# A change to a kernel

A Trainium2 kernel in raw Bass. Each change is traced through the code before it is run; then its result is given, and at the end why.

## The inputs

From the reference program:

~~~python
D_MODEL = 1024
BATCH = 1
SEQ = 256
DEPTH = 4
N_MIXERS = 3
BLOCK = 128
N_BUCKETS = 32
MAX_DISTANCE = 128
N_BIAS_CH = 16
DA_HEADS = 8
DA_QK_DIM = 64
DA_V_DIM = 2 * DA_QK_DIM
SB_HEADS = 16
SB_DIM = D_MODEL // SB_HEADS
SW_Q_HEADS = 16
SW_KV_HEADS = 4
SW_DIM = 64
SW_WINDOW = 128
D_FF = 2752
CONV_W = 3
EPS = 1e-6
NEG = -1e30
N_A = (DEPTH + 2) // 3
N_B = (DEPTH + 1) // 3
N_C = DEPTH // 3
DEPTH_2 = 1
PLE_DIM = 256
D_POOL = 512
POOL_WINDOWS = (2, 4, 8, 16)
N_POOL_GROUPS = len(POOL_WINDOWS)
POOL_GROUP = D_POOL // N_POOL_GROUPS
D_ATTN = D_MODEL - D_POOL
N_HEADS = 8
HEAD_DIM = D_ATTN // N_HEADS
MOBA_BLOCK = 256
MOBA_TOPK = 3
Q_CHUNK = 32
NUM_BUCKETS = 32
D_FF_2 = 2816
CONV_WIDTH = 3
D_IN = D_POOL + 3 * D_ATTN
_drawn_inputs = setup_inputs
def setup_inputs(seed=0):
    out = dict(first_inputs(seed))
    for name, value in second_inputs(seed + 1).items():
        if name != "x":
            out[name + "_2"] = value
    return out
def setup_inputs(seed=0):
    import zlib
    import numpy as np
    out = dict(_drawn_inputs(seed))
    spreads = {}
    factors = {'sw_sinks': 4.085, 'conv_b_2': 5.066}
    for name, (base, spread) in spreads.items():
        noise = np.random.default_rng([zlib.crc32(name.encode()), seed]).standard_normal(out[name].shape)
        drawn = base * np.exp(spread * noise) if base else spread * noise
        out[name] = __import__('jax').numpy.asarray(drawn.astype(out[name].dtype))
    for name, factor in factors.items():
        out[name] = (out[name] * factor).astype(out[name].dtype)
    return out
~~~

## The kernel

This version passes the check below. Parts that the changes do not touch are left out, as marked.

~~~python
from contextlib import ExitStack
import numpy as np
import concourse.bass as bass
import concourse.mybir as mybir
from concourse.alu_op_type import AluOpType as ALU
F32 = mybir.dt.float32
F32R = mybir.dt.float32r
ACT = mybir.ActivationFunctionType
P = 128
S = 256
QB = 128
D = 1024
DT = D // P
FT = 22
RING = 3
# ... lines 16 to 49 left out
def build(nc, xT, w_std, w_down, w_gate, params, consts, lam, onehot, tables, pT, out):
    ctx = ExitStack()
    with ctx:
        def sb(name, shape, dt=F32):
            return ctx.enter_context(nc.sbuf_tensor(name, shape, dt))
        def sem(name):
            return ctx.enter_context(nc.semaphore(name))
# ... lines 57 to 71 left out
        tmp = sb("tmp", [P, 12, S])
# ... lines 73 to 79 left out
        prob = tmp[:, 0:6, :].rearrange("p a b -> p (a b)").rearrange("p (h m c) -> p h m c", h=2, m=2)
        probT = tmp[:, 6:12, :].rearrange("p a b -> p (a b)").rearrange("p (h m c) -> p h m c", h=2, m=2)
        hf = tmp[:, 4:12, :]
        cgate, cval = tmp[:, 0:3, :], tmp[:, 3:6, :]
        banks = [ctx.enter_context(nc.psum_tensor(f"bank{b}", [P, 2 * S], F32)) for b in range(8)]
        pj = banks[0:3]
        val_bank = banks[3:6]
        sc = banks[3:5]
        tp = banks[5:7]
# ... lines 89 to 94 left out
        used = sem("used")
        bank_free = sem("bank_free")
# ... lines 97 to 118 left out
        h_lo_odd = sem("h_lo_odd")
        conv_init = sem("conv_init")
        conv_part = sem("conv_part")
        gated = sem("gated")
        prod_done = sem("prod_done")
        act_hi_done = sem("act_hi_done")
        act_free = sem("act_free")
        pad_zero = sem("pad_zero")
        bias_in = [sem(f"bias_in{b}") for b in range(2)]
        scores_done = sem("scores_done")
        scores_taken = sem("scores_taken")
        dve_step = sem("dve_step")
        nmax_ready = sem("nmax_ready")
        sink_shift = sem("sink_shift")
        exp_done = sem("exp_done")
        probs_done = sem("probs_done")
        trans_done = sem("trans_done")
        probT_done = sem("probT_done")
        pv_done = sem("pv_done")
        head_out = sem("head_out")
        head_sq = sem("head_sq")
        head_stat = sem("head_stat")
        head_rstd = sem("head_rstd")
        head_norm = sem("head_norm")
        mix_hi = sem("mix_hi")
        mix_lo = sem("mix_lo")
        log_done = sem("log_done")
        sp_done = sem("sp_done")
        sp_masked = sem("sp_masked")
        cum_done = sem("cum_done")
        a_exp = sem("a_exp")
        a_masked = sem("a_masked")
        pool_hi = sem("pool_hi")
        pooled = sem("pooled")
        vec_psum = sem("vec_psum")
        vec_sb = sem("vec_sb")
        vec_out = sem("vec_out")
        tab_in = sem("tab_in")
# ... lines 157 to 162 stand in the diff
        vec_dram = nc.dram_tensor("vec_dram", (3, 16, NVEC), F32, kind="Internal")
        def param(name, k=0, width=1):
            at = PARAM[name] + k
            return par[:, bass.ds(at, width)] if not isinstance(at, int) else par[:, at:at + width]
        def gain_of(app, k):
            if app >= 8:
                return param(("mix_pre", "ffn_pre")[app - 8], k)
            return param(("attn_norm", "ffn_norm")[app % 2], app // 2 * DT + k)
        def first_scaled_count(ffn, v):
            return 2 * ffn + v + 1
        def raw_count(app, k):
            return (app - 1) * DT + k + 1
        def raw_engine(app, k):
            if app >= 8:
                return int(k not in ((1, 4), (1, 3, 5))[app - 8])
            return int(k >= 6 or (app % 2 and k % 2))
        def raw_lo_count(app, k):
# ... lines 180 to 185 stand in the diff
        added = parts = 0
        for name, singles in ([("x", False)]
                              + [(f"{k}{l}", k == "down") for l in range(4) for k in ("wo", "down")]
                              + [("final", False), ("wo4", False), ("res_a", False), ("down4", True)]):
            SUMS[name] = (added, parts, len(SUMS))
            added, parts = added + (7 if singles else 5), parts + (8 if singles else 5)
        def is_single(name):
            return name[0:4] == "down"
        def sum_part(name, j):
            if is_single(name):
                return (j, j + 1), (0, S), j % 2
            if j < 3:
                return (2 * j, 2 * j + 2), (0, 2 * S), j % 2
            return (j + 3, j + 4), ((j - 3) * S, (j - 2) * S), 1
        block = ctx.enter_context(nc.Block())
        @block.sync
        def _(sp):
            for n in range(2):
                a, b = n * DT // 2, (n + 1) * DT // 2
                sp.dma_start(x[:, a:b, :], xT[:, a:b, :]).then_inc(x_in[n], 16)
            sp.dma_start(cst[:, :], consts).then_inc(consts_in, 16)
            source = {STD: w_std, DOWN: w_down, GATE: w_gate}
            seen = {STD: 0, DOWN: 0, GATE: 0}
            def load(c, slot, width, row, wait=True):
                if wait:
                    sp.wait_ge(lo_ready, c - RING + 1)
                sp.dma_start(w_raw[:, slot, 0:width], source[width][row]).then_inc(arrived[slot], 16)
            c = 0
            while c < CHUNKS:
                width = SIZES[c]
                n = 1
                while c + n < CHUNKS and SIZES[c + n] == width:
                    n += 1
                row = seen[width]
                k = 0
                if c == 0:
                    for k in range(RING):
                        load(k, k, width, k, wait=False)
                        if k == 0:
                            sp.dma_start(par[:, :], params).then_inc(setup_in, 16)
                    k = RING
                turns = (n - k) // RING
                if turns > 1:
                    with sp.Fori(0, turns) as i:
                        for j in range(RING):
                            load(i * RING + (c + k + j), slot_of(c, k + j), width, i * RING + (row + k + j))
                    k += turns * RING
                while k < n:
                    load(c + k, slot_of(c, k), width, row + k)
# ... lines 235 to 244 stand in the diff
                act.wait_ge(arrived[slot], turn * 16 + 16)
                act.copy(w_hi[:, slot, 0:width], w_raw[:, slot, 0:width]).then_inc(hi_ready, 1)
            def split_hi_halves(c0):
                n = c0 + RING
                act.wait_ge(used, c0 + 1)
                act.wait_ge(arrived[n % RING], n // RING * 16 + 16)
                for a, signal in ((0, half_hi), (STD // 2, hi_ready)):
                    act.copy(w_hi[:, n % RING, a:a + STD // 2], w_raw[:, n % RING, a:a + STD // 2])\
                       .then_inc(signal, 1)
            def next_split(c0, k, i=None):
                n = c0 + k + RING
                if i is None and n >= CHUNKS:
                    return
                shift = 0 if i is None else i * RING
                act.wait_ge(used, shift + (c0 + k + 1))
                turn = n // RING if i is None else i + n // RING
                split_hi(shift + n, n % RING, SIZES[n], turn)
            def squares(name, j, source=None):
                (a, b), (to, end), n = sum_part(name, j)
                busy = max(j - 1, 0) if is_single(name) else (0, 0, 1, 3, 0)[j]
                if busy:
                    act.wait_ge(acc_done, SUMS[name][0] + busy)
                if source is None:
                    source = x[:, a:b, :].rearrange("p a b -> p (a b)")
                act.activation(sq[:, n, to:end], source, ACT.Square).then_inc(sq_ready, 1)
            chained = [0]
            def chain(ins):
                chained[0] += 1
                ins.then_inc(chain_a, 1)
                act.wait_ge(chain_a, chained[0])
            def rms(norm):
                act.wait_ge(stat_done, norm + 1)
                chain(act.activation(rstd[:, :], ov[:, 0:S], ACT.Ln, bias=odd[:, 7:8], scale=1.0 / D))
                act.activation(rstd[:, :], rstd[:, :], ACT.Exp, scale=-0.5).then_inc(rstd_done, 1)
            def split_h(app):
                for k in range(DT):
                    act.wait_ge(hf_done, app * DT + k + 1)
                    if app and k < DT - 1:
                        act.wait_ge(raw_used, raw_count(app, k) - (app - 1))
                    elif app:
                        act.wait_ge(used, first_chunk[app] + 1)
# ... lines 286 to 291 left out
            def exps(s_half, slot, sink):
# ... lines 293 to 296 left out
                for m in range(2):
                    for qb, (a, b) in enumerate(((0, QB), (QB, CAUSAL))):
# ... lines 299 to 303 left out
            def copy_probT(s_half, slot, maps):
                act.wait_ge(trans_done, s_half + 1)
                for m in range(maps):
                    last = act.copy(probT[:, slot, m, :], tp[m][:, 0:CAUSAL])
# ... lines 308 to 316 left out
            def head_rms(d_half, slot):
                act.wait_ge(head_stat, d_half + 1)
                act.activation(u_sb[:, 2 + slot, :], tp[1][:, 0:S], ACT.Ln, bias=odd[:, 7:8],
# ... lines 320 to 326 left out
            def evac_qk(c, slot, to):
                act.wait_ge(used, c + 1)
                act.mul(proj[:, 2 * to, :], pj[slot][:, 0:S], 0.125)
                act.copy(proj[:, 2 * to + 1, :], pj[slot][:, S:2 * S]).then_inc(bank_free, 1)
            def evac_v(c, slot, half):
                act.wait_ge(used, c + 1)
                if half is not None:
                    act.wait_ge(pv_done, half + 1)
                act.copy(vtok[:, :, :], pj[slot][:, :].rearrange("p (b f) -> p b f", b=2)).then_inc(bank_free, 1)
# ... lines 336 to 351 left out
            for kind, c0, n in STAGES:
                if kind in ("da", "sb", "sw", "mix"):
# ... lines 354 to 364 left out
                    if kind == "mix":
                        for k in range(2):
                            if k:
                                act.wait_ge(bank_free, RING + c0 + 1)
                                act.wait_ge(used, c0 + k + 1)
                                act.copy(u_sb[:, 2 * k:2 * k + 2, :].rearrange("p a b -> p (a b)"),
                                         pj[slot_of(c0, k)][:, :]).then_inc(bank_free, 1)
# ... lines 372 to 374 left out
                    if kind in ("da", "mix"):
# ... lines 376 to 378 left out
                        def group(i, more):
# ... lines 380 to 388 left out
                            if not more and not da:
                                act.wait_ge(used, at + 1)
                                for g in range(4):
                                    bank = pj[slot_of(g0, g // 2 * 2)]
# ... lines 393 to 438 left out
                    elif kind == "sb":
                        def logs(b, slot):
                            act.wait_ge(scores_done, b + (half + slot + 1))
                            for m in range(2):
                                act.activation(prob[:, slot, m, :], (sc, tp)[slot][m][:, 0:CAUSAL], ACT.Abs)\
# ... lines 444 to 452 left out
                        def a_exps(b, slot):
                            act.wait_ge(cum_done, b + slot + 1)
                            bank = (sc, tp)[slot]
# ... lines 456 to 490 left out
                    else:
                        def evac_q(c, pair):
                            act.wait_ge(used, c + 1)
                            act.mul(proj[:, 2 * pair:2 * pair + 2, :].rearrange("p a b -> p (a b)"),
                                    pj[c % RING][:, :], 0.125).then_inc(bank_free, 1)
                        act.wait_ge(bank_free, RING + c0 + 1)
                        next_split(c0, 0)
                        act.wait_ge(used, c0 + 2)
                        act.copy(u_sb[:, 0:2, :].rearrange("p a b -> p (a b)"), pj[slot_of(c0, 1)][:, :])\
# ... lines 500 to 518 left out
                elif kind == "wo":
                    name = f"wo{layer}"
                    last_bank = val_bank[slot_of(c0, 3)]
                    def squared(k):
# ... lines 523 to 531 left out
                        else:
                            act.wait_ge(used, c0 + min(k, 3) + 1)
                        (a, b), _, _ = sum_part(name, k)
                        source = (last_bank[:, 0:S] if k == 4 else
                                  pj[slot_of(c0, k)][:, 0:(b - a) * S])
                        squares(name, k, source)
                        done = act.copy(tmp[:, a:b, :].rearrange("p a b -> p (a b)"), source)
# ... lines 539 to 574 left out
                elif kind == "up":
                    convs = 2 if ffn < 4 else 1
                    def half_step(j, c, slot):
                        act.wait_ge(used, c + 1)
                        act.wait_ge(act_free, j + ffn * FT + 1)
                        at = j * 8 + PARAM["conv"] + ffn * FT * 8
                        act.activation(cgate[:, slot, :], pj[slot][:, 0:S], ACT.Identity, bias=par[:, at + 3:at + 4],
# ... lines 582 to 586 left out
                    def step(j, c, slot, split):
# ... lines 588 to 591 left out
                        act.wait_ge(used, c + 1)
                        act.wait_ge(act_free, n_ + 1)
                        for v in range(convs):
                            bank, to = ((pj, cgate), (val_bank, cval))[v]
# ... lines 596 to 614 left out
                                 lambda: next_split(c0, k, i))
                    for j in range(turns * RING + 1, n):
                        step(j, c0 + j, slot_of(c0, j), lambda: next_split(c0, j))
                    ffn += 1
                elif kind == "down":
                    load_tables(EXP_AND_LN)
                    name = f"down{layer}"
                    for k in range(DT):
                        if layer < 4:
                            act.wait_ge(bank_free, RING + c0 + k + 1)
                            squares(name, k)
                            if layer < 3:
                                raw_high(app, k)
                        else:
                            act.wait_ge(used, c0 + k + 1)
                            squares(name, k, pj[slot_of(c0, k)][:, 0:S])
                            act.copy(tmp[:, k, :], pj[slot_of(c0, k)][:, 0:S]).then_inc(bank_free, 1)
                        if k < DT - 1:
                            next_split(c0, k)
                    if layer == 3:
                        rms(SUMS[name][2])
                        postponed.append((c0, DT - 1))
                        for j in range(5):
                            for k in range(*sum_part("final", j)[0]):
                                act.wait_ge(x_ready, k + 1)
                                raw_high(app, k)
                            squares("final", j)
                        prev = "final"
                    elif layer == 4:
                        act.wait_ge(p_in, 16)
                        act.copy(act_hi[:, 0:2, :], u_sb[:, 0:2, :]).then_inc(p_hi, 1)
                        rms(SUMS[name][2])
                        for k in range(DT):
                            act.wait_ge(hf_done, app * DT + k + 1)
                            act.copy(h_hi[:, k, :], x[:, k, :]).then_inc(h_hi_done, 1)
                        next_split(c0, DT - 1)
                    else:
                        prev = name
# ... lines 653 to 663 stand in the diff
            def wait_step():
                dve.wait_ge(dve_step, steps[0])
            def split_lo(c, slot, width):
                dve.wait_ge(hi_ready, c + 1)
                dve.tensor_tensor(w_lo[:, slot, 0:width], w_raw[:, slot, 0:width],
                                  w_hi[:, slot, 0:width].bitcast(F32), ALU.subtract).then_inc(lo_ready, 1)
            def split_lo_halves(c0, layer):
                n = c0 + RING
                for a, wanted, count, signal in ((0, half_hi, layer + 1, half_lo),
                                                 (STD // 2, hi_ready, n + 1, lo_ready)):
                    part = slice(a, a + STD // 2)
                    dve.wait_ge(wanted, count)
                    dve.tensor_tensor(w_lo[:, n % RING, part], w_raw[:, n % RING, part],
                                      w_hi[:, n % RING, part].bitcast(F32), ALU.subtract).then_inc(signal, 1)
            def next_split(c0, k, i=None):
                n = c0 + k + RING
                if i is None and n >= CHUNKS:
                    return
                split_lo(n if i is None else i * RING + n, n % RING, SIZES[n])
            def add_squares(name, j):
                n = sum_part(name, j)[2]
                total = acc[:, 0:S]
                dve.wait_ge(sq_ready, SUMS[name][1] + j + 1)
                if is_single(name):
                    terms = [(total, sq[:, n, 0:S])]
                    before = j
                else:
                    terms = [(total, sq[:, n, 0:S]), (total, sq[:, n, S:2 * S])]
                    before = max(2 * j - 1, 0)
                    if j == 0:
                        terms = [(sq[:, n, 0:S], sq[:, n, S:2 * S])]
                for k, (a, b) in enumerate(terms):
                    if SUMS[name][0] + before + k:
                        dve.wait_ge(acc_done, SUMS[name][0] + before + k)
                    if j == 0 and is_single(name):
                        dve.tensor_copy(total, b).then_inc(acc_done, 1)
                    else:
                        dve.tensor_tensor(total, a, b, ALU.add).then_inc(acc_done, 1)
            def normalise(app, norm):
# ... lines 703 to 707 left out
                for k in range(DT):
                    dve.scalar_tensor_tensor(hf[:, k, :], x[:, k, :], gain_of(app, k), rstd[:, :],
                                             ALU.mult, ALU.mult).then_inc(hf_done, 1)
# ... lines 711 to 713 left out
            def raw_low(app, k):
                dve.wait_ge(raw_hi, raw_count(app, k))
                dve.scalar_tensor_tensor(h_lo[:, k, :], x[:, k, :], gain_of(app, k), h_hi[:, k, :].bitcast(F32),
                                         ALU.mult, ALU.subtract).then_inc(raw_lo[1], 1)
            def scaled_first(c, to, factors):
                dve.wait_ge(used, c + 1)
                for t, factor in enumerate(factors):
                    last = dve.scalar_tensor_tensor(to[:, t, :], pj[c % RING][:, t * S:t * S + S], factor,
                                                    rstd[:, :], ALU.mult, ALU.mult)
                last.then_inc(bank_free, 1)
            def take_scores(half, s_half, turn, slot, sink):
# ... lines 725 to 727 left out
                for m in range(2):
                    table = (act_hi, act_lo)[m]
                    for qb, (a, b, keys) in enumerate(((0, QB, QB), (QB, CAUSAL, S))):
# ... lines 731 to 737 left out
                if sink is None:
                    dve.tensor_scalar(small[:, slot, 1, :], small[:, slot, 0, :], -1.0, None, ALU.mult)\
                       .then_inc(nmax_ready, 1)
                else:
# ... lines 742 to 746 left out
                    dve.tensor_scalar(small[:, slot, 1, :], small[:, slot, 0, :], -1.0, None, ALU.mult)\
# ... lines 748 to 750 left out
            def divide(s_half, slot, sink, base, lam_col=None):
# ... lines 752 to 762 left out
                if lam_col is None:
                    for m in range(2):
                        for qb, (a, b) in enumerate(spans):
                            n = 2 * m + qb
                            last = dve.tensor_scalar(prob[:, slot, m, a:b], prob[:, slot, m, a:b],
                                                     small[:, slot, 3, n:n + 1], None, ALU.mult)
                else:
                    step(dve.tensor_scalar(small[:, slot, 4, 0:2], small[:, slot, 3, 2:4], lam_col, None, ALU.mult))
                    for qb, (a, b) in enumerate(spans):
                        ins = dve.tensor_scalar(prob[:, slot, 1, a:b], prob[:, slot, 1, a:b],
                                                small[:, slot, 4, qb:qb + 1], None, ALU.mult)
                    step(ins)
                    for qb, (a, b) in enumerate(spans):
                        last = dve.scalar_tensor_tensor(prob[:, slot, 0, a:b], prob[:, slot, 0, a:b],
                                                        small[:, slot, 3, qb:qb + 1], prob[:, slot, 1, a:b],
                                                        ALU.mult, ALU.add)
                last.then_inc(probs_done, 1)
                return done
            def add_normed(gain, signal, after=None):
                def scaled(k):
                    dve.scalar_tensor_tensor(tmp[:, k, :], tmp[:, k, :], param(gain, k),
                                             rstd[:, :], ALU.mult, ALU.mult).then_inc(dve_step, 1)
                    steps[0] += 1
                scaled(0)
                for k in range(DT):
# ... lines 788 to 790 left out
                    dve.tensor_tensor(x[:, k, :], x[:, k, :], tmp[:, k, :], ALU.add).then_inc(signal, 1)
# ... lines 792 to 797 left out
            def head_normed(d_half, slot, da_layer):
                dve.wait_ge(head_rstd, d_half * 2 + 2)
                dve.scalar_tensor_tensor(u_sb[:, slot, :], u_sb[:, slot, :], odd[:, 4 + da_layer:5 + da_layer],
                                         u_sb[:, 2 + slot, :], ALU.mult, ALU.mult).then_inc(head_norm, 1)
# ... lines 802 to 805 left out
            for b, free in enumerate([bank_free] * RING + [act_free] * RING):
# ... lines 807 to 814 left out
            def first_layer():
# ... lines 816 to 819 left out
                for l in range(2):
                    for a in range(2):
                        dve.tensor_tensor_reduce(tmp[:, 0, 64 * (2 * l + a):64 * (2 * l + a) + 64],
                                                 lam_sb[:, l, 128 * a:128 * a + 64],
                                                 lam_sb[:, l, 128 * a + 64:128 * a + 128], 1.0, 0.0,
                                                 ALU.mult, ALU.add, odd[:, 2 * l + a:2 * l + a + 1])\
# ... lines 826 to 831 left out
                for l in range(2):
                    dve.tensor_tensor(odd[:, 2 * l:2 * l + 1], odd[:, 2 * l + 1:2 * l + 2], odd[:, 2 * l:2 * l + 1],
                                      ALU.subtract).then_inc(dve_step, 1)
                    dve.tensor_scalar(odd[:, 4 + l:5 + l], param("subln", l), 1.0 - lambda_init(3 * l), None,
                                      ALU.mult).then_inc(dve_step, 1)
# ... lines 837 to 858 left out
            for kind, c0, n in STAGES:
                if kind in ("da", "sb", "sw", "mix"):
# ... lines 861 to 877 left out
                    if kind in ("da", "mix"):
# ... lines 879 to 883 left out
                        def group(i, more):
# ... lines 885 to 895 left out
                            if not more and not da:
                                dve.wait_ge(pool_hi, 4)
                                for g in range(4):
                                    bank = pj[slot_of(g0, g // 2 * 2)]
                                    last = dve.scalar_tensor_tensor(act_lo[:, g, :], bank[:, g % 2 * S:g % 2 * S + S],
                                                                    param("pool_scale", g),
                                                                    act_hi[:, g, :].bitcast(F32),
                                                                    ALU.mult, ALU.subtract)
# ... lines 904 to 933 left out
                    elif kind == "sb":
                        def softplus(b, slot):
                            for m in range(2):
                                bank = (sc, tp)[slot]
# ... lines 938 to 980 left out
                elif kind == "wo":
                    name = f"wo{layer}"
                    def added_to_x(k):
# ... lines 984 to 987 left out
                        else:
                            dve.wait_ge(used, c0 + min(k, 3) + 1)
                        (a, b), _, _ = sum_part(name, k)
                        xk = x[:, a:b, :].rearrange("p a b -> p (a b)")
                        bank = val_bank[slot_of(c0, 3)] if k == 4 else pj[slot_of(c0, k)]
                        dve.tensor_tensor(xk, bank[:, 0:(b - a) * S], xk, ALU.add)\
# ... lines 994 to 1021 left out
                elif kind == "up":
                    def half_step(j, c, slot):
                        at = j * 8 + PARAM["conv"] + ffn * FT * 8
                        dve.wait_ge(conv_init, (j + ffn * FT) * 2 + 2)
                        dve.scalar_tensor_tensor(cgate[:, slot, 1:S], pj[slot][:, 0:S - 1], par[:, at + 1:at + 2],
                                                 cgate[:, slot, 1:S], ALU.mult, ALU.add).then_inc(conv_part, 3)
                        dve.wait_ge(conv_part, (j + ffn * FT) * 3 + 3)
                        dve.scalar_tensor_tensor(cgate[:, slot, 2:S], pj[slot][:, 0:S - 2], par[:, at:at + 1],
                                                 cgate[:, slot, 2:S], ALU.mult, ALU.add).then_inc(bank_free, 1)
                        next_split(c, 0)
                        dve.wait_ge(gated, j + ffn * FT + 1)
                        dve.tensor_tensor(cval[0:HALF, slot, :], cgate[0:HALF, slot, :], cval[0:HALF, slot, :],
                                          ALU.mult).then_inc(prod_done, 1)
                    def step(j, c, slot, split):
# ... lines 1036 to 1044 left out
                        if first:
                            dve.wait_ge(used, c + 1)
                            for v, bank in enumerate((pj, val_bank)):
                                dve.tensor_tensor(u_sb[:, v, :], bank[slot][:, 0:S], rstd[:, :],
                                                  ALU.mult).then_inc(first_scaled, 1)
                        def source(v):
                            return u_sb[:, v, :] if first else (pj, val_bank)[v][slot][:, 0:S]
                        def tap(v, lag):
                            to = (cgate, cval)[v]
                            return dve.scalar_tensor_tensor(
                                to[:, slot, lag:S], source(v)[:, 0:S - lag],
                                par[:, bass.ds(at + (4 * v + 2 - lag), 1)], to[:, slot, lag:S],
                                ALU.mult, ALU.add)
# ... lines 1058 to 1067 left out
                        if convs == 2:
                            dve.wait_ge(bank_free, c + (RING + 1))
                            dve.tensor_tensor(cval[:, slot, :], cgate[:, slot, :], cval[:, slot, :],
                                              ALU.mult).then_inc(prod_done, 1)
                        else:
                            dve.tensor_tensor(cval[:, slot, :], source(1), cgate[:, slot, :],
                                              ALU.mult).then_inc(bank_free, 1)
# ... lines 1075 to 1083 left out
                elif kind == "down":
                    name = f"down{layer}"
                    for k in range(DT):
                        if layer < 4:
                            dve.wait_ge(used, c0 + k + 1)
                            dve.tensor_tensor(x[:, k, :], pj[slot_of(c0, k)][:, 0:S], x[:, k, :], ALU.add)\
                               .then_inc(x_main, 1)
                            dve.wait_ge(x_main, layer * DT + k + 1)
                            dve.tensor_tensor(x[:, k, :], pj[slot_of(c0, k)][:, S:2 * S], x[:, k, :], ALU.add)\
                               .then_inc(bank_free, 1)
                        if k < DT - 1:
                            add_squares(name, k)
                        if layer < 3 and raw_engine(app, k):
                            raw_low(app, k)
                        if k < DT - 1:
                            next_split(c0, k)
                    if layer == 3:
                        dve.wait_ge(rstd_done, SUMS[name][2] + 1)
                        for k in range(DT):
                            dve.scalar_tensor_tensor(x[:, k, :], x[:, k, :], param("final_norm", k),
                                                     rstd[:, :], ALU.mult, ALU.mult).then_inc(x_ready, 1)
                            sum_behind("final", k)
                        postponed.append((c0, DT - 1))
                        prev = "final"
                    elif layer == 4:
                        dve.wait_ge(p_hi, 1)
                        dve.tensor_tensor(act_lo[:, 0:2, :], u_sb[:, 0:2, :], act_hi[:, 0:2, :].bitcast(F32),
                                          ALU.subtract).then_inc(p_lo, 1)
                        dve.wait_ge(rstd_done, SUMS[name][2] + 1)
                        def low(k):
                            if k % 2:
                                dve.wait_ge(h_hi_done, app * DT + k)
                                dve.tensor_tensor(h_lo[:, k - 1, :], x[:, k - 1, :],
                                                  h_hi[:, k - 1, :].bitcast(F32),
                                                  ALU.subtract).then_inc(h_lo_even, 1)
                        add_normed("ffn_post", hf_done, low)
                        next_split(c0, DT - 1)
                    else:
                        prev = name
# ... lines 1123 to 1135 stand in the diff
            def bias_dma(table, s, slot, pair, free=True):
                if free:
                    pool.wait_ge(scores_taken, s - 1)
                for m, to in enumerate((act_hi, act_lo)):
                    src = bass.AP(tensor=vec_dram, offset=pair * (2 * NVEC) + (table * 16 + m) * NVEC,
                                  ap=[[1, P], [1, S]])
                    pool.dma_start(to[:, 8 + slot, :].bitcast(F32), src).then_inc(bias_in[slot], 16)
            def low_odd(app, source):
                for k in range(1, DT, 2):
                    pool.wait_ge(h_hi_done, app * DT + k + 1)
                    pool.tensor_tensor(h_lo[:, k, :], source[:, k, :], h_hi[:, k, :].bitcast(F32),
                                       ALU.subtract).then_inc(h_lo_odd, 1)
            products = [0]
            def raw_low(app):
                for k in range(DT):
                    if raw_engine(app, k):
                        continue
                    pool.wait_ge(raw_hi, raw_count(app, k))
                    products[0] += 1
                    pool.tensor_scalar(proj[:, k % 4, :], x[:, k, :], gain_of(app, k), None, ALU.mult)\
                        .then_inc(xg_done, 1)
                    pool.wait_ge(xg_done, products[0])
                    pool.tensor_tensor(h_lo[:, k, :], proj[:, k % 4, :], h_hi[:, k, :].bitcast(F32),
                                       ALU.subtract).then_inc(raw_lo[0], 1)
            own = [0]
            def step(ins):
                own[0] += 1
                ins.then_inc(pooled, 1)
                pool.wait_ge(pooled, own[0])
            for t in range(2):
                pool.dma_start(u_sb[0:33, 2 * t:2 * t + 2, :].rearrange("p a b -> p (a b)")[:, 0:NVEC], onehot[t])\
                    .then_inc(tab_in, 16)
            pool.dma_start(proj[0:33, 4, 0:48], tables).then_inc(tab_in, 16)
            pool.dma_start(proj[:, 2:4, :], lam).then_inc(tab_in, 16)
            s_half = ffn = app = layer = 0
            for kind, c0, n in STAGES:
                if kind in ("da", "sw", "mix"):
                    table = {"da": 0, "sw": 1, "mix": 2}[kind]
                    halves = 4 if kind == "mix" else 8
                    if c0:
                        pool.wait_ge(used, c0)
                    if c0 == 0:
                        low_odd(app, hf)
                        pool.wait_ge(vec_sb, 3)
                        for t, src in enumerate((sq[0:16, 0, 0:NVEC], sq[0:16, 1, 0:NVEC], acc[0:16, 0:NVEC])):
# ... lines 1181 to 1187 left out
                    if kind == "mix":
                        pool.wait_ge(bank_free, RING + c0 + 2)
                        for g, w in enumerate(WINDOWS):
# ... lines 1191 to 1197 left out
                            pool.tensor_tensor(dst[:, 0:16], src[:, 0:16], param("inv_count", 16 * g, 16), ALU.mult)
                            step(pool.tensor_scalar(dst[:, 16:S], src[:, 16:S], 1.0 / w, None, ALU.mult))
# ... lines 1200 to 1259 left out
        def _(pe):
            def product(dst, weights, moving, start=True, stop=True, shared=False):
                for k, ((wh, wl), (xh, xl)) in enumerate(zip(weights, moving)):
# ... lines 1263 to 1267 left out
            def wide_product(bank, weights, moving, start, stop):
                for k, ((wh, wl), (xh, pair)) in enumerate(zip(weights, moving)):
# ... lines 1270 to 1281 left out
            def outputs(slot, tile, dst):
                return product(dst, [w_tile(slot, k, 2 * P, tile * P) for k in range(DT)],
                               [h_tile(k) for k in range(DT)])
            def first_outputs(app, sums, shared=True, raw=None):
                for k in range(DT):
# ... lines 1287 to 1290 left out
                    for n, (dst, operands) in enumerate(sums):
# ... lines 1292 to 1300 left out
                    for n, (dst, operands) in enumerate(sums):
# ... lines 1302 to 1309 left out
            def pair(c, slot, dsts, app, shared=True, raw=None):
                chunk_ready(c)
                first_outputs(app, [(dst, lambda k, t=t: (w_tile(slot, k, 2 * P, t * P), h_tile(k), False))
                                    for t, dst in enumerate(dsts)], shared, raw).then_inc(used, 1)
            def project(c, slot, app=None, raw=None):
                if app is not None:
                    pair(c, slot, (pj[slot][:, 0:S], pj[slot][:, S:2 * S]), app, raw=raw)
                    return
                chunk_ready(c)
                outputs(slot, 0, pj[slot][:, 0:S])
                outputs(slot, 1, pj[slot][:, S:2 * S]).then_inc(used, 1)
            def project_half(c, slot, tile):
                if tile == 0:
                    chunk_ready(c)
                done = outputs(slot, tile, pj[slot][:, tile * S:tile * S + S])
                if tile:
                    done.then_inc(used, 1)
            def out_part(c, slot, tile, a, b, dst=None, start=None):
# ... lines 1328 to 1331 left out
                done = product(pj[slot][:, tile * S:tile * S + S] if dst is None else dst,
# ... lines 1333 to 1335 left out
                if tile and b == DT:
                    done.then_inc(used, 1)
                return done
            def project_tokens(slot, at, a, width, blocks=(0, 1)):
                for b in blocks:
                    done = product(pj[slot][:, at + b * width:at + (b + 1) * width],
# ... lines 1342 to 1344 left out
                if blocks[-1] == 1:
                    done.then_inc(used, 1)
# ... lines 1347 to 1369 left out
            def transposes(s_half, slot, maps):
                pe.wait_ge(probs_done, s_half + 1)
                for m in range(maps):
                    for b in range(3):
                        done = pe.transpose(tp[m][:, b * P:b * P + P], prob[:, slot, m, b * P:b * P + P], ident)
                done.then_inc(trans_done, 1)
            def heads(half, slot, columns):
# ... lines 1377 to 1379 left out
                for m, a in enumerate(columns):
# ... lines 1381 to 1395 left out
            for kind, c0, n in STAGES:
                if kind in ("da", "mix"):
# ... lines 1398 to 1416 left out
                    def head_statistic(d, slot):
                        pe.wait_ge(head_sq, d + 1)
                        pe.matmul(tp[1][:, 0:S], ones, u_sb[:, 2 + slot, :], start=True, stop=True)\
                          .then_inc(head_stat, 1)
                    def beside(i, more, k, part):
# ... lines 1422 to 1433 left out
                        elif k == 0:
                            bank = pj[slot_of(g0, (0, 2)[part])]
# ... lines 1436 to 1443 left out
                            if part:
                                done.then_inc(used, 1)
# ... lines 1446 to 1498 left out
                elif kind == "sb":
                    def sb_scores(b, slot):
                        bank = (sc, tp)[slot]
# ... lines 1502 to 1509 left out
                    def cumulate(b, slot):
                        pe.wait_ge(sp_masked, (b + slot) * 2 + 2)
                        bank = (sc, tp)[slot]
# ... lines 1513 to 1598 left out
                elif kind == "wo":
# ... lines 1600 to 1617 left out
                    for t, dst in enumerate((pj[slot][:, 0:S], val_bank[slot][:, 0:S])):
# ... lines 1619 to 1628 left out
                elif kind == "up":
                    def up(c, slot):
                        chunk_ready(c)
                        outputs(slot, 0, pj[slot][:, 0:S])
                        outputs(slot, 1, val_bank[slot][:, 0:S]).then_inc(used, 1)
                    slot0 = slot_of(c0, 0)
                    pair(c0, slot0, (pj[slot0][:, 0:S], val_bank[slot0][:, 0:S]), app, shared=False, raw=prev)
                    slot1 = slot_of(c0, 1)
                    pair(c0 + 1, slot1, (pj[slot1][:, 0:S], val_bank[slot1][:, 0:S]), app, shared=False)
# ... lines 1638 to 1642 left out
                    if layer < 4:
                        chunk_ready(c0 + n - 1)
                        slot = slot_of(c0, n - 1)
                        outputs(slot, 0, pj[slot][:, 0:S]).then_inc(used, 1)
# ... lines 1647 to 1649 left out
                elif kind == "down":
                    def down(c, slot, a=0, b=FT):
# ... lines 1652 to 1654 left out
                        if layer < 4:
                            hidden = [(act_hi[:, k, :], act_both[:, k, :, :].rearrange("p a b -> p (a b)"))
                                      for k in range(a, b)]
                            done = wide_product(pj[slot], weights, hidden, a == 0, b == FT)
                        else:
                            hidden = [(act_hi[:, k, :], act_lo[:, k, :]) for k in range(a, b)]
                            done = product(pj[slot][:, 0:S], weights, hidden, start=a == 0, stop=b == FT)
                        if b == FT:
                            done.then_inc(used, 1)
                    early = FT - 3
                    if layer == 0:
                        pe.wait_ge(pad_zero, 1)
                    pe.wait_ge(act_free, RING + ffn * FT + early)
                    for k in range(2):
                        down(c0 + k, slot_of(c0, k), 0, early)
                    pe.wait_ge(act_free, RING + ffn * FT + FT)
                    for k in range(2):
                        down(c0 + k, slot_of(c0, k), early, FT)
                    with pe.Fori(0, 2) as i:
                        for k in range(RING):
                            down(i * RING + (c0 + 2 + k), slot_of(c0, 2 + k))
                    prev = f"down{layer}"
                    if layer >= 3:
                        statistic(prev)
                        prev = "final"
                    ffn += 1
                    layer += 1
                else:
                    def embedding(k):
                        slot = slot_of(c0, k)
                        chunk_ready(c0 + k)
                        for t in range(2):
                            product(val_bank[k % 3][:, t * S:t * S + S],
                                    [w_tile(slot, DT + f, 2 * P, t * P) for f in range(2)],
                                    [(act_hi[:, f, :], act_lo[:, f, :]) for f in range(2)])
                    pe.wait_ge(p_lo, 1)
                    embedding(0)
                    embedding(1)
                    slot0 = slot_of(c0, 0)
                    for k in range(n):
                        slot = slot_of(c0, k)
                        if k > 1:
                            embedding(k)
                        if k == 0:
                            first_outputs(app, [(pj[slot][:, t * S:t * S + S],
# ... lines 1700 to 1705 stand in the diff
    return w.reshape(-1, P, w.shape[-1]).transpose(1, 0, 2)
def _chunk(*columns):
    return _rows(np.concatenate(columns, axis=1)).reshape(P, -1)
def _vector(v):
    return v.reshape(-1, P).T
def _heads(w, heads):
    return np.concatenate([w[:, 64 * h:64 * h + 64] for h in heads], axis=1)
def _buckets():
    dist = np.arange(NVEC) - 127
    d = np.maximum(dist, 0)
    large = 16 + (np.log(np.maximum(d, 1).astype(np.float32) / np.float32(16))
                  / np.float32(np.log(128 / 16)) * np.float32(16)).astype(np.int32)
    bucket = np.where(d < 16, d, np.minimum(large, 31))
    return dist, np.where(dist < 0, 32, bucket)
def kernel(**inputs):
    import concourse.bacc as bacc
    from concourse.bass_utils import run_bass_kernel_spmd as run
    a = {k: np.asarray(v) for k, v in inputs.items()}
    FF = a["ffn_w_down"].shape[1]
    std, down = [], []
    def grouped(w, first, groups, k_at, v_at):
        for i in range(groups):
            for t in (2 * i, 2 * i + 1):
                std.append(_chunk(w[:, first + P * t:first + P * t + P], w[:, k_at + P * t:k_at + P * t + P]))
            std.append(_chunk(w[:, v_at + 2 * P * i:v_at + 2 * P * i + 2 * P]))
    def pairs(w):
        for k in range(4):
            std.append(_chunk(w[:, 2 * P * k:2 * P * k + 2 * P]))
    def ffn(up, dn, width):
        pad = FT * P - width
        gate, val = (np.pad(up[:, g * width:(g + 1) * width], ((0, 0), (0, pad))) for g in range(2))
        for j in range(FT):
            if pad and j == FT - 1:
                half = P - pad
                std.append(_chunk(gate[:, P * j:P * j + half], val[:, P * j:P * j + half],
                                  np.zeros((D, 2 * pad), np.float32)))
            else:
                std.append(_chunk(gate[:, P * j:P * j + P], val[:, P * j:P * j + P]))
# ... lines 1744 to 1818 left out
~~~

## The check

Each version is built for the chip and then run in the instruction-level simulator with its race detector on. The run must end, and the outputs must be finite and agree with the reference within bounds. A version can fail by a data race, a semaphore race, a deadlock, NaN or inf, wrong values, a read of memory that it has not written, or a refusal by the build. The simulator fills memory that was never written with NaN and refuses most reads of bytes that still belong to an earlier tile.

## Change 1, to the kernel above

~~~diff
--- before.py
+++ after.py
@@ -157,6 +157,7 @@
         p_in = sem("p_in")
         p_hi = sem("p_hi")
         p_lo = sem("p_lo")
+        gate_half = sem("gate_half")
         sig_done = sem("sig_done")
         out_ready = sem("out_ready")
         stored = sem("stored")
@@ -180,6 +181,7 @@
             e = raw_engine(app, k)
             return sum(raw_engine(a, t) == e for a in range(1, app + 1) for t in range(DT if a < app else k + 1))
         first_chunk = [c0 for kind, c0, _ in STAGES if kind in ("da", "sb", "sw", "mix", "up")]
+        OUT_TILES = ((0, 2), (2, 4), (4, 6), (6, 7), (7, 8))
         def slot_of(c0, k):
             return (c0 + k) % RING
         SUMS = {}
@@ -235,10 +237,10 @@
                     k += 1
                 seen[width] += n
                 c += n
-            for k in range(4):
-                sp.wait_ge(out_ready, k + 1)
-                sp.dma_start(out[:, 2 * k:2 * k + 2, :], x[:, 2 * k:2 * k + 2, :]).then_inc(stored, 16)
-            sp.wait_ge(stored, 64)
+            for n, (a, b) in enumerate(OUT_TILES):
+                sp.wait_ge(out_ready, n + 1)
+                sp.dma_start(out[:, a:b, :], x[:, a:b, :]).then_inc(stored, 16)
+            sp.wait_ge(stored, 16 * len(OUT_TILES))
         @block.scalar
         def _(act):
             def split_hi(c, slot, width, turn):
@@ -653,11 +655,13 @@
                         postponed.append((c0, DT - 1))
                     layer += 1
                 else:
-                    for k in range(n):
-                        act.wait_ge(used, c0 + k + 1)
-                        act.activation(tmp[:, 2 * k:2 * k + 2, :].rearrange("p a b -> p (a b)"),
-                                       pj[slot_of(c0, k)][:, :], ACT.Sigmoid).then_inc(sig_done, 1)
-                        next_split(c0, k)
+                    for a, b in OUT_TILES:
+                        k, t = a // 2, a % 2
+                        act.wait_ge(gate_half if a == 6 else used, 1 if a == 6 else c0 + k + 1)
+                        act.activation(tmp[:, a:b, :].rearrange("p a b -> p (a b)"),
+                                       pj[slot_of(c0, k)][:, t * S:(t + b - a) * S], ACT.Sigmoid).then_inc(sig_done, 1)
+                        if k < 3:
+                            next_split(c0, k)
         @block.vector
         def _(dve):
             steps = [0]
@@ -1123,13 +1127,16 @@
                         postponed.append((c0, DT - 1))
                     layer += 1
                 else:
-                    for k in range(n):
-                        next_split(c0, k)
-                        both = tmp[:, 2 * k:2 * k + 2, :].rearrange("p a b -> p (a b)")
-                        xk = x[:, 2 * k:2 * k + 2, :].rearrange("p a b -> p (a b)")
-                        dve.wait_ge(sig_done, k + 1)
-                        dve.tensor_tensor(both, val_bank[k % 3][:, :], both, ALU.mult).then_inc(bank_free, 1)
-                        dve.wait_ge(bank_free, RING + c0 + k + 1)
+                    for m, (a, b) in enumerate(OUT_TILES):
+                        k, t = a // 2, a % 2
+                        if k < 3:
+                            next_split(c0, k)
+                        both = tmp[:, a:b, :].rearrange("p a b -> p (a b)")
+                        xk = x[:, a:b, :].rearrange("p a b -> p (a b)")
+                        dve.wait_ge(sig_done, m + 1)
+                        dve.tensor_tensor(both, val_bank[k % 3][:, t * S:(t + b - a) * S], both, ALU.mult)\
+                           .then_inc(bank_free, 1)
+                        dve.wait_ge(bank_free, RING + c0 + m + 1)
                         dve.tensor_tensor(xk, xk, both, ALU.add).then_inc(out_ready, 1)
         @block.gpsimd
         def _(pool):
@@ -1700,6 +1707,10 @@
                                                  lambda k_, t=t: (w_tile(slot0, k_, 2 * P, t * P), h_tile(k_), False))
                                                 for t in range(2)]).then_inc(used, 1)
                             continue
+                        if k == n - 1:
+                            outputs(slot, 0, pj[slot][:, 0:S]).then_inc(gate_half, 1)
+                            outputs(slot, 1, pj[slot][:, S:2 * S]).then_inc(used, 1)
+                            continue
                         outputs(slot, 0, pj[slot][:, 0:S])
                         outputs(slot, 1, pj[slot][:, S:2 * S]).then_inc(used, 1)
 def _rows(w):
~~~

### Trace

1. The hunks in order.
 - New semaphore `gate_half`.
 - `OUT_TILES = ((0, 2), (2, 4), (4, 6), (6, 7), (7, 8))`: five pieces in place of four.
 - SP stores by piece: waits on `out_ready`, then `stored` to 16 * 5 = 80.
 - ACT: five sigmoids from `pj` into `tmp`; the piece with a == 6 waits on `gate_half`, the others on `used`.
 - DVE: five multiplies of `val_bank` with `tmp`, five adds into `x`; `bank_free` and `out_ready` rise five times.
 - PE: for k == n - 1, tile 0 increments `gate_half` and tile 1 increments `used`, both in the bank `pj[slot]`.

2. SP stores. Pieces 0 to 4 wait for `out_ready` 1 to 5, and DVE is the one engine shown that raises it, once per add, in piece order. Column ranges 0:2, 2:4, 4:6, 6:7, 7:8 cover 0:8 once. Five DMAs at 16 give 80, and the final wait asks for 80, the full total, so sharing the semaphore does not let it pass early. This hunk is consistent.

3. Indices in ACT and DVE.
 - First trip (0, 2): k = 0, t = 0, bank columns 0:(0+2)*S = 0:512.
 - Middle trip (4, 6): k = 2, t = 0, columns 0:512.
 - Fourth (6, 7): k = 3, t = 0, columns 0:(0+1)*256 = 0:256.
 - Last (7, 8): k = 3, t = 1, columns 256:(1+1)*256 = 512.
 The `tmp` slice has 512, 512, 512, 256, 256 elements after the rearrange. Shapes agree, and each gate half meets its own value half, since `embedding` writes tile t at `t * S`.

4. Can splitting be skipped or doubled? The old loops called `next_split(c0, k)` for k 0 to 3. The new ones call it for k 0, 1, 2. The call for k = 3 targets chunk c0 + 6. The store hunk follows the end of the chunk stream and this stage is the last kind, with four chunks, so CHUNKS = c0 + 4 and k = 1, 2, 3 return at `if i is None and n >= CHUNKS`. Only k = 0 splits chunk c0 + 3. The pieces with k = 3 make no call. Nothing is lost.

5. Counts on `bank_free`. Before the stage the running count for chunk c0 is RING + c0, as the old wait `RING + c0 + k + 1` shows. Piece m raises it to RING + c0 + m + 1 and DVE waits for that same number before the add, so its read of `both` follows the multiply's completion. Does PE get a free bank for chunk c0 + 3? The body of `chunk_ready` is left out. The reuse it has to cover is of chunk c0's banks, `pj[slot0]` and `val_bank[0]`, and the first increment, from piece 0, is unchanged in meaning: DVE has read `val_bank[0]`, and ACT's sigmoid had already finished with `pj[slot0]`. The fifth increment comes after the last chunk, where no PE work remains. No early release arises.

6. Counts on `used` and `gate_half`. `used` gets one increment per chunk: k = 0 through `first_outputs`, k = 1, 2 through the old pair, k = 3 through tile 1. The total is c0 + 4, which piece (7, 8) waits for as c0 + 3 + 1. `gate_half` is raised once and waited for once with 1. No deadlock follows from these two counts: PE waits on nothing between the two `outputs` calls in printed lines, and ACT's waits on `gate_half` and `used` are met by PE's increments.

7. Values for piece (6, 7). DVE reads `val_bank[0][:, 0:256]` after `sig_done` reaches 4. That came after ACT saw `gate_half`, which rode on the final matmul of tile 0. `embedding(3)` was issued earlier on PE, and the Trainium skill's TensorE page says matmuls complete in program order, so the value half is complete. It lies in `banks[3]`, which PE does not write again. No unordered access there.

8. Now the gate bank. `pj = banks[0:3]`, and each bank is `[P, 2 * S]` of F32: 512 * 4 = 2048 bytes, exactly one 2 KiB PSUM bank. For k = 3, slot = (c0 + 3) % 3 = c0 % 3, so both tiles are in the one bank `pj[slot]`, bytes 0:1024 and 1024:2048, on all 128 partitions. PE runs:
 `outputs(slot, 0, pj[slot][:, 0:S]).then_inc(gate_half, 1)`
 `outputs(slot, 1, pj[slot][:, S:2 * S]).then_inc(used, 1)`
 ACT runs, after `gate_half` >= 1:
 `act.activation(tmp[:, a:b, :]..., pj[slot_of(c0, k)][:, t * S:(t + b - a) * S], ACT.Sigmoid)`
 which for a = 6 reads `pj[slot][:, 0:256]`.
 What orders tile 1's matmuls against that read? PE has no wait between the two calls, and ACT does not wait for `used` c0 + 4 until piece (7, 8). Nothing orders them.

9. Is the disjoint column range enough? The Trainium skill's PSUM page says two different engines on one bank and 32-partition quadrant at once raise a collision, disjoint columns included, that the hardware does not stall, and that guarding must be by bank and quadrant. Tile 1 sums over DT = 8 row tiles with high and low parts, so it is a run of many 256-column matmuls. ACT's read starts shortly after tile 0 ends, provided ACT is idle by then, and falls inside that run. If ACT were late the overlap could be missed, but no semaphore forces that. The sigmoids of k = 0 to 2 have likely finished in the usual pacing, because they wait for `used` c0 + 3 at most, and PE's work for `embedding(3)` and tile 0 lies between that count and `gate_half`.

10. Do the accumulate bits add a second fault? Tile 1's first matmul clears bits over the bank, but tile 0's group is closed and the clearing leaves the data. Values would be intact without the collision. For contrast, the `up` and `wo` stages put halves that are consumed apart in `pj[slot]` and `val_bank[slot]`, two banks; here both halves share one.

11. The other pieces: k = 0 to 2 wait for `used`, so the whole bank is written before ACT reads it. For piece (7, 8), `used` c0 + 4 follows all of tile 1. DVE does not read `pj` here. The operands are legal: ACT and DVE may read PSUM, and each DVE multiply takes one PSUM input.

12. Weighing: counts, indices, stores and splits hold. The fault is piece (6, 7): ACT reads bank `pj[c0 % 3]` while PE writes its other half, with no order between them. The forecast is a PSUM bank conflict reported as a race; a pass remains possible only if the detector compares bytes rather than banks.

Verdict before the run: it fails with a data race (chance of passing: 13 in 100).

### Result

The version failed with a data race.

~~~text
PsumBankConflict: PSUM bank conflict (core 0): Activation READ(bank2) and the earlier PE WRITE(bank2) both use PSUM bank 2, partitions 0-31, and nothing orders them: the earlier instruction is PE instruction #11204 and engine Activation is only synchronized with PE instructions through #11185.
Prior Instruction I-13372 :  PE Matmult out=[dt.float32@bank2_set+256:[[512, 128], [1, 256]]] in=[dt.float32r@h_hi_set+1536:[[2048, 128], [1, 256]], dt.float32r@w_hi_set+7296:[[8448, 128], [1, 128]]] start_tensor_calc=False stop_tensor_calc=False tile_size=(128, 128) tile_position=(0, 0) 
Current Instruction I-2928 : ACT Activation wait:S[gate_half]>=1 out=[dt.float32@tmp_set+1536:[[3072, 128], [1, 256]]] in=[dt.float32@bank2_set:[[512, 128], [1, 256]], 0, 1, 0] func=ActivationFunctionType.Sigmoid  update:S[sig_done]++1
~~~

## Trying a fix

Steps 8 and 9 found this: PE #11204 writes `bank2_set+256`, tile 1, while the `gate_half` sigmoid reads `bank2_set`; Activation is synchronized only through #11185. Tile 1 needs another bank, and `pj[slot_of(c0, 1)]` is free once `bank_free` reaches `RING + c0 + 2`.

~~~diff
--- before.py
+++ after.py
@@ -660,5 +660,6 @@
                         act.wait_ge(gate_half if a == 6 else used, 1 if a == 6 else c0 + k + 1)
                         act.activation(tmp[:, a:b, :].rearrange("p a b -> p (a b)"),
-                                       pj[slot_of(c0, k)][:, t * S:(t + b - a) * S], ACT.Sigmoid).then_inc(sig_done, 1)
+                                       pj[slot_of(c0, 1 if t else k)][:, t * S:(t + b - a) * S],
+                                       ACT.Sigmoid).then_inc(sig_done, 1)
                         if k < 3:
                             next_split(c0, k)
@@ -1710,5 +1711,6 @@
                         if k == n - 1:
                             outputs(slot, 0, pj[slot][:, 0:S]).then_inc(gate_half, 1)
-                            outputs(slot, 1, pj[slot][:, S:2 * S]).then_inc(used, 1)
+                            pe.wait_ge(bank_free, RING + c0 + 2)
+                            outputs(slot, 1, pj[slot_of(c0, 1)][:, S:2 * S]).then_inc(used, 1)
                             continue
                         outputs(slot, 0, pj[slot][:, 0:S])
~~~

The two gate halves now lie in different banks. Piece 1's multiply waits for `sig_done` 2 before it raises `bank_free`, so the earlier sigmoid has finished with the reused bank. Later `bank_free` increments follow the counted ones, and that multiply depends only on earlier PE chunks, so neither a semaphore race nor a deadlock is expected. The remaining risk is a fault in left-out lines that the first report hid. Chance of passing: 91 in 100.

The patched version passed the check.

The run confirms that the gate halves in two banks, with the five pieces kept, satisfy the race detector and the value check; the patched version was not run on a chip. The patch cures the fault. It gives up PE's free run from tile 0 into tile 1, which now waits for piece 1's multiply. `banks[6]`, which lies outside `pj` and `val_bank`, would likely need no such wait, but its other uses are partly left out.

## Why change 1 failed

The deciding rule, in the Trainium skill's PSUM page and enforced by the check, is that two engines must be ordered by PSUM bank and 32-partition quadrant, not by address.

Before the change the two gate halves shared a bank too, but ACT waited for `used`, raised after tile 1.

The fault could also show on a chip: the PSUM page reports `PSUM_COLLISION`, status 1004 and wrong read data when such accesses overlap, disjoint columns included.

The trace in hindsight. The forecast before change 1 was run was right. Step 8 decided it by placing both tiles in one 2048-byte bank with no wait between PE's second tile and ACT's read; step 9 then ruled out disjoint columns as a defence. The result settles step 12's doubt whether the detector compares bytes or banks: columns 0:256 and 256:512 share no byte, yet it objected.

The patched version keeps the five pieces, the splits and the `bank_free` and `stored` counts and passes, which supports steps 2, 4 and 5 and the counts of step 6 in the simulator. It also supports step 3, except that the last piece's gate slice keeps its columns and moves to `pj[slot_of(c0, 1)]`. Step 6's remark that PE waits on nothing between the two `outputs` calls holds for the failing version and no longer for the patched one. Step 5 rested on the left-out body of `chunk_ready`, and step 4 inferred `CHUNKS` = c0 + 4 from an unprinted stage list.

To carry over. When a change signals a consumer after only part of a PSUM bank is complete, check whether the producer's next writes fall in the same bank and quadrants; separate columns do not replace an order or a second bank.
